# A change to a kernel

A Trainium2 kernel in Tile. Each change is traced through the code before it is run; then its result is given, and at the end why.

## The inputs

From the reference program:

~~~python
D_MODEL = 1024
BATCH = 1
SEQ = 256
DEPTH = 2
N_EVEN = (DEPTH + 1) // 2
N_ODD = DEPTH // 2
DN_ALPHA = (2.0 * DEPTH) ** 0.25
DN_BETA = (8.0 * DEPTH) ** -0.25
LN_EPS = 1e-5
NEG = -1e30
Q_BLOCK = 128
GM_WIDTH = D_MODEL // 2
GM_GROUPS = 4
GM_GROUP_DIM = GM_WIDTH // GM_GROUPS
GM_CHUNK = 128
MLA_HEADS = 8
MLA_NOPE = 64
MLA_ROPE = 32
MLA_V = 64
MLA_Q_RANK = D_MODEL // 4
MLA_KV_RANK = D_MODEL // 8
ROPE_BASE = 10000.0
AB_IN = 2 * GM_WIDTH + MLA_Q_RANK + MLA_KV_RANK + MLA_ROPE
AB_MIX = GM_WIDTH + MLA_HEADS * MLA_V
AB_SPLITS = (GM_WIDTH, 2 * GM_WIDTH, 2 * GM_WIDTH + MLA_Q_RANK,
             2 * GM_WIDTH + MLA_Q_RANK + MLA_KV_RANK)
NSA_HEADS = 16
NSA_GROUPS = 2
NSA_HPG = NSA_HEADS // NSA_GROUPS
NSA_DH = 64
NSA_CMP_LEN = 32
NSA_CMP_STRIDE = 16
NSA_CMP_HIDDEN = 256
NSA_SEL_LEN = 64
NSA_TOPK = 8
NSA_SEL_QBLOCK = 64
NSA_WINDOW = 512
NSA_BRANCHES = 3
NSA_KV = NSA_GROUPS * NSA_DH
C_MIX = NSA_HEADS * NSA_DH
NSA_FORCE = 1e4
MOE_GROUPS = 4
~~~

The reference program's inputs, by name, type and shape:

~~~text
x: float32 [1, 256, 1024]
positions: int32 [1, 256]
ab_w_in: float32 [1, 1024, 1440]
ab_gm_ln_g: float32 [1, 512]
ab_gm_ln_b: float32 [1, 512]
ab_gm_ws: float32 [1, 4, 128, 128]
ab_gm_bs: float32 [1, 4, 128]
ab_mla_q_norm: float32 [1, 256]
ab_mla_kv_norm: float32 [1, 128]
ab_mla_w_uq: float32 [1, 256, 768]
ab_mla_w_uk: float32 [1, 128, 512]
ab_mla_w_uv: float32 [1, 128, 512]
ab_w_o: float32 [1, 1024, 1024]
c_w_in: float32 [1, 1024, 1840]
c_cmp_pos: float32 [1, 2, 32, 64]
c_w_ck1: float32 [1, 2048, 256]
c_w_ck2: float32 [1, 256, 64]
c_w_cv1: float32 [1, 2048, 256]
c_w_cv2: float32 [1, 256, 64]
c_gate_b: float32 [1, 48]
c_w_o: float32 [1, 1024, 1024]
moe_w_rg: float32 [2, 1024, 4]
moe_b_rg: float32 [2, 4]
moe_w_re: float32 [2, 1024, 32]
moe_b_re: float32 [2, 32]
moe_w_gate: float32 [2, 32, 1024, 256]
moe_w_up: float32 [2, 32, 1024, 256]
moe_w_down: float32 [2, 32, 256, 1024]
ln1_g: float32 [2, 1024]
ln1_b: float32 [2, 1024]
ln2_g: float32 [2, 1024]
ln2_b: float32 [2, 1024]
~~~

## The kernel

This version passes the check below. Parts that the changes do not touch are left out, as marked.

~~~python
import math
from contextlib import ExitStack
from functools import partial
import numpy as np
import concourse.bass as bass
import concourse.tile as tile
from concourse import mybir
from concourse.masks import make_identity
F32 = mybir.dt.float32
F32R = mybir.dt.float32r
BF16 = mybir.dt.bfloat16
I32 = mybir.dt.int32
AF = mybir.ActivationFunctionType
ALU = mybir.AluOpType
AX = mybir.AxisListType.X
PSUM = bass.MemoryType.PSUM
SEQ, D = 256, 1024
ALPHA = float(4.0 ** 0.25)
EPS = 1e-5
NEG = -1e30
KC = D // 128
HEADS0, NOPE, ROPE = 8, 64, 32
SCALE0 = float((NOPE + ROPE) ** -0.5)
SCALE1 = 0.125
NBLK = 15
GELU_A = math.sqrt(0.044715)
GELU_B = math.sqrt(2.0 / math.pi)
NQ = 8
NR = 40
RING = 21
BUFS = (4, 4)
SM = (14, 5)
# ... lines 33 to 38 stand in the diff
         + [(f"WO{i}", 2048) for i in range(4)],
         [("KVC", 2048), ("NAT0", 1216), ("NAT1", 1472), ("KSW", 2048), ("CK0", 2048), ("CK1", 2048), ("CV0", 2048),
          ("CV1", 2048)] + [(f"Q{i}", 2048) for i in range(4)] + [(f"WO{i}", 2048) for i in range(4)])
ORDER = ("A0 P xTl P P A1 P V0 V1 U0 P U1 P xTh yTh P X P qT UQ UKV Z kT Y SG WO1 P yTl P P M M M WO3 P WO2 M  "
         "M M WO0 M M M P M M M P M P M P M M",
         "NAT1 P P NAT0 P KSW xTl xTh P P KVC P Q0 P P X Z P QA Y Q1 P P P CK0 CK1 CV1 CV0 Q2 P P QB Q3 M P M  "
         "M WO0 P M P M M WO2 M M P WO1 M WO3 M M P M M P M M M M M")
WARM = (4, 0)
W1 = (7, 0)
AUTO = (6, 7)
PV = (1,)
WP = ()
POOL = ((1, 3), (9, 10))
PLAN = dict(p=[-4.8, 1.9, 5.2, 7.3, 10.0, 15.9, 18.9, 24.2, 28.5, 36.3, 40.5, 46.0], spl=2.6, pq=0.65,
            nat=8.5, blk=[6.0, 15.5], cmp=[15.1, 17.1], key=10.2,
            net=[20.0, 20.4, 22.1, 22.5, 24.6, 25.1, 26.5], qe=2.4,
            cm=[[29.1, 30.3, 31.3, 32.3], [54.8, 55.7, 55.8, 58.4]],
            b=[22.2, 28.0, 35.7, 43.1, 50.6, 57.9, 63.5, 73.7], s=[-1.7, 0.0, 1.5], hi=1.1, ex=1.1, we=2.3,
# ... lines 57 to 71 stand in the diff
        for n in range(NBLK):
# ... lines 73 to 78 stand in the diff
    c[:, C_FRQ] = np.tile(freq, 8)
    for r in (0, 64):
        c[r:r + 32, C_FRQ + 1] = 0.25
        c[r:r + 32, C_FRQ + 2] = math.pi / 2
        c[r:r + 64, C_FRQ + 3] = 1.0
        c[r + 32:r + 48, C_FRQ + 3] = -1.0
    mask = np.where(p[:, None] >= p[None, :], 0.0, NEG)
    return c, np.concatenate([p[:, None] < p[None, :], mask], 1).astype(np.float32)
class Ring:
    def __init__(self, pool, nc, size):
        self.pool, self.nc = pool, nc
        self.items, self.tiles, self.at = [], {}, 0
        self.places = list(range(size))
    def add(self, key, src=None, cols=2048, dtype=F32):
        self.items.append((key, src, cols, dtype))
    def pump(self, upto=None):
        while self.at < len(self.items) and self.places and (upto is None or self.at < upto):
            key, src, cols, dtype = self.items[self.at]
            place = self.places.pop(0)
            t = self.pool.tile([128, 2048], dtype, name=f"ring{self.at}", tag=f"ring{place}", bufs=1)
# ... lines 99 to 104 left out
    def renew(self, key, dtype):
        place = self.tiles[key][1]
        self.renewed = getattr(self, "renewed", 0) + 1
        t = self.pool.tile([128, 2048], dtype, name=f"renewed{self.renewed}", tag=f"ring{place}", bufs=1)
        self.tiles[key] = (t, place)
    def free(self, *keys):
        self.places += [self.tiles[key][1] for key in keys]
        self.pump()
def trunk(ctx, tc, a, out):
    nc = tc.nc
    consts = ctx.enter_context(tc.tile_pool(name="consts", bufs=1))
    ringp = ctx.enter_context(tc.tile_pool(name="ring", bufs=1))
    work = ctx.enter_context(tc.tile_pool(name="work", bufs=1))
    psum = ctx.enter_context(tc.tile_pool(name="psum", bufs=1, space=PSUM))
    V, S, G, T = nc.vector, nc.scalar, nc.gpsimd, nc.tensor
    cnt = [0]
    def nm(p):
        cnt[0] += 1
        return f"{p}_{cnt[0]}"
    def w4(dt=F32):
        return work.tile([128, 1024], dt, name=nm("w4"), tag="w4", bufs=2)
    def p2(dt=F32):
        return work.tile([128, 512], dt, name=nm("p2"), tag="p2", bufs=BUFS[0])
# ... lines 128 to 131 left out
    def sm(n):
        size = 18 if n <= 18 else 64
        return work.tile([128, size], F32, name=nm("sm"), tag=f"s{size}", bufs={18: SM[0], 64: SM[1]}[size])[:, :n]
    def k1(dt=F32):
        return work.tile([128, 256], dt, name=nm("k1"), tag="k1", bufs=BUFS[1])
    def ps(tag):
        bufs = {"A": 2, "S": 2, "T": 2, "O": 1, "C": 1}[tag]
        return psum.tile([128, 512], F32, name=nm("ps" + tag), tag=tag, bufs=bufs)
    def mm(o, lhsT, rhs, start, stop):
        T.matmul(o, lhsT, rhs, start=start, stop=stop, skip_group_check=True)
    x = consts.tile([128, 2, D], F32, name="x")
    cst = consts.tile([128, C_END], F32, name="cst")
    tri = k1()
    posi = k1(I32)[:, 0:128]
# ... lines 146 to 150 left out
    ring = Ring(ringp, nc, RING)
    m0, m1, moe = a["m0"], a["m1"], a["moe"]
    pairs = [0, 0]
    def add(layer, names):
        slots = {n: (i, c) for i, (n, c) in enumerate(SLOTS[layer])}
        pre = 0
        for e in names.split():
# ... lines 158 to 165 left out
            elif e in slots:
                i, c = slots[e]
# ... lines 168 to 170 left out
        add_moe(layer, pre, 12 * len(QUADS[layer]))
        ring.add(("R", layer))
    def add_moe(l, lo, hi):
        for i in range(lo, hi):
            q = QUADS[l][i // 12]
            ring.add((l, q, i % 12), moe[l, q, i % 12])
    for l in range(2):
        add(l, ORDER[l])
    def load_router(l):
        wr[0] = work.tile([128, KC, NR], F32, name=f"wr{l}", tag="wr", bufs=1)
        nc.sync.dma_start(wr[0], a["wr"][l].rearrange("p (k n) -> p k n", k=KC))
    def first_loads():
# ... lines 183 to 189 left out
        dma(cst, a["cst"])
# ... lines 191 to 197 left out
    ident = consts.tile([128, 128], F32, name="ident")
# ... lines 199 to 207 left out
    def first_constants():
        make_identity(nc, ident)
        V.tensor_copy(idb, ident)
    def more_constants():
# ... lines 212 to 216 left out
        V.tensor_scalar(aident, ident, ALPHA, None, op0=ALU.mult)
        V.tensor_copy(maskb, tri[:, 128:256])
        V.tensor_copy(trib, tri[:, 0:128])
    def bcast_rows(o, row, n):
        for i in range(n):
            mm(o[:, i * 128:(i + 1) * 128], ident[:, row + i:row + i + 1].to_broadcast([128, 128]), vec, i == 0, True)
    def rsqrt(v, eps, scale=None):
        n = v.shape[-1]
        t, r = sm(n), sm(n)
        if scale is None:
            V.tensor_scalar(t, v, eps, None, op0=ALU.add)
        else:
            V.tensor_scalar(t, v, scale, eps, op0=ALU.mult, op1=ALU.add)
        G.tensor_tensor(r, t, mhalf[:, :n], op=ALU.pow)
        return r
    HALF = [slice(0, 512), slice(512, 1024)]
    turns = [0]
    def split(src, n, small=False, sub=None):
        if small:
            w = []
            turns[0] += 1
            for h in range(n // 512):
                w.append([quarter(small - 1, turns[0] % 2 * 2 + i) for i in range(2)] if h else (p2(F32R), p2(F32R)))
                evac_split(*w[h], src[:, HALF[h]])
# ... lines 241 to 244 left out
        S.activation(hi, src, AF.Copy)
        (sub or V).tensor_tensor(lo, src, hi.bitcast(F32), op=ALU.subtract)
        return key, (hi, lo)
    def evac_split(hi, lo, src):
        S.activation(hi, src, AF.Copy)
        V.tensor_tensor(lo, src, hi.bitcast(F32), op=ALU.subtract)
# ... lines 251 to 254 left out
    def transpose_x(h, l, t, f):
        p = ps("T")
        for i in range(4):
            k = 4 * f + i
            T.transpose(p[:, i * 128:(i + 1) * 128], x[:, t, k * 128:(k + 1) * 128], ident)
        sl = (slice(None), slice(4 * f, 4 * f + 4), slice(t * 128, (t + 1) * 128))
        p = p.rearrange("p (k n) -> p k n", k=4)
        S.activation(h[sl], p, AF.Copy)
        return lambda: V.tensor_tensor(l[sl], p, h[sl].bitcast(F32), op=ALU.subtract)
    def warm(n, tag="T"):
        if n == 0:
            return
        p = ps(tag)
# ... lines 268 to 272 left out
    class Fill:
# ... lines 274 to 283 left out
        def rest(self):
# ... lines 285 to 287 left out
    class Splits:
# ... lines 289 to 294 left out
        def ahead(self):
            if self.at < len(self.parts):
                key, c0, n, last = self.parts[self.at]
                self.ready.append(split(ring.get(key)[:, c0:c0 + n], n, self.layer + 1 if self.at in self.small else 0, G if self.at in self.pool else V))
                if last:
                    ring.free(key)
# ... lines 301 to 306 left out
        def done(self):
            key = self.out.pop(0)
            if key is not None:
                ring.free(key)
    def gelu2(o, src, n, shape=None):
        b, c = p2()[:, :n], p2()[:, :n]
        S.activation(b, src, AF.Square, scale=GELU_A)
        V.scalar_tensor_tensor(c, b, 1.0, src, op0=ALU.add, op1=ALU.mult)
        S.activation(b, c, AF.Tanh, scale=GELU_B)
# ... lines 316 to 319 left out
    def stats(src, st=None):
        if st is None:
            st = sm(12).rearrange("p (h s) -> p h s", h=2)
            for h in range(2):
                V.bn_stats(st[:, h], src[h])
        mv = sm(2)
        V.bn_aggr(mv, st)
        return mv[:, 0:1], rsqrt(mv[:, 1:2], EPS)
    def gain_bias(l):
        o = ring.get(("R", l))
        for i in range(4):
            p = ps("T")
            bcast_rows(p, 32 * l + 16 + 4 * i, 4)
            S.activation(o[:, 512 * i:512 * i + 512], p, AF.Copy)
        return o[:, 0:1024], o[:, 1024:2048]
    def router_prep(l):
        w = wr[0]
        g, b = [col[:, P_LN + 16 * l + 8 * j:P_LN + 16 * l + 8 * j + 8, None].to_broadcast([128, KC, NR]) for j in range(2)]
        t = p2()
        wb, sums = t[:, 0:KC * NR].rearrange("p (k n) -> p k n", k=KC), t[:, KC * NR:(KC + 2) * NR]
        G.tensor_tensor(wb, w, b, op=ALU.mult)
        G.tensor_tensor(w, w, g, op=ALU.mult)
        for i, v in enumerate((wb, w)):
            V.tensor_reduce(sums[:, i * NR:(i + 1) * NR], v.rearrange("p k n -> p n k"), axis=AX, op=ALU.add)
        p = ps("C")
        mm(p[:, 0:2 * NR], oneh.to_broadcast([128, 128]), sums, True, False)
        mm(p[:, 0:NR], ident[:, V_RB + l:V_RB + l + 1].to_broadcast([128, 128]), vec[:, 0:NR], False, True)
        r = work.tile([128, 2, NR], F32, name=nm("rb"), tag="rb", bufs=2)
# ... lines 348 to 354 left out
    def project(l):
        acc = [[ps("A"), ps("A")], [ps("S"), ps("S")]]
        ks = WO_ORDER[l]
        ws = Splits([((f"WO{k // 2}", l), k % 2 * 1024, 1024, k ^ 1 in ks[:j]) for j, k in enumerate(ks)], 1, SMALL, layer=l)
        ys = [y_parts(l, k) for k in range(KC)]
        held = []
        def products(t, i):
            k = ks[i]
            if i == 0:
                for h in range(2):
                    mm(acc[t][h], aident, x[:, t, HALF[h]], True, False)
            y = [part[:, t * 128:(t + 1) * 128] for part in ys[k]]
            for h in range(2):
                w = held[i][h] if i in SMALL else [part[:, HALF[h]] for part in held[i]]
                mm3(acc[t][h], y, w, False, i == KC - 1)
# ... lines 370 to 376 left out
        return acc, step, products
    def close_mixer(l, rb, acc, step, products):
        nn, nm_ = [], []
        def raw(t):
            for h in range(2):
                S.activation(x[:, t, HALF[h]], acc[t][h], AF.Copy)
            return x[:, t], *stats(acc[t])
        def affine(h, of):
            p = ps("T")
            bcast_rows(p, 32 * l + 8 * of + 4 * h, 4)
            for t in range(2):
                xs = x[:, t, HALF[h]]
                V.tensor_tensor(xs, xs, p, op=(ALU.mult, ALU.add)[of])
        affines = [partial(affine, h, of) for h in range(2) for of in range(2)]
        def normalise(t):
            n, mean, r = nn[t]
            nmr = sm(1)
            V.scalar_tensor_tensor(nmr, mean, -1.0, r, op0=ALU.mult, op1=ALU.mult)
            nm_.append(nmr)
            for h in range(2):
                S.activation(n[:, HALF[h]], n[:, HALF[h]], AF.Identity, bias=nmr, scale=r)
        def scaled(t, o):
            r, nmr = nn[t][2], nm_[t]
            lb, lg = sm(NR), sm(NR)
# ... lines 401 to 403 left out
        for j in range(AUTO[l], KC):
# ... lines 405 to 408 left out
        products(1, KC - LAG)
        o0 = logits(l, xt)
        for i in range(KC - LAG + 1, KC):
            products(1, i)
        ring.free(*[(k, l) for k in (("yTh", "yTl"), ("QA", "QB"))[l]], ("X", l))
        w32 = work.tile([128, 2, 32], F32, name=nm("w32"), tag="w32", bufs=1)
        lg0 = scaled(0, o0)
        nn.append(raw(1))
        acc2 = [[ps("A"), ps("A")], [ps("S"), ps("S")]]
        for h in range(2):
            mm(acc2[0][h], zerob, idb[:, None, :].to_broadcast([128, 4, 128]), True, False)
        warm(2)
        xt = transposed(nn[1][0], True)
        selb = work.tile([128, 2, 32], BF16, name=nm("selb"), tag="selb", bufs=1)
        weights0 = route(lg0, 0, selb, w32)
        normalise(1)
        o1 = logits(l, xt)
        for h in range(2):
# ... lines 427 to 433 stand in the diff
        warm(W1[1])
        c = P_LN + 16 * l
        xg = halves_of(w4())
        gain = col[:, c:c + 8], col[:, c + 8:c + 16]
        second = pick(dd, xg, gain)
        def rest():
# ... lines 440 to 446 stand in the diff
        for i, (t, h) in enumerate(steps):
            for t1, h1 in steps[begun:i + ahead]:
                V.scalar_tensor_tensor(x[:, t1, HALF[h1]], acc[t1][h1], mr[t1][0], g[:, HALF[h1]], op0=ALU.subtract, op1=ALU.mult)
            begun = max(begun, i + ahead)
            if i == 0:
                mean, r = mr[1]
                rest, nmr = x[:, 1, HALF[1]], sm(1)
                V.scalar_tensor_tensor(nmr, mean, -1.0, r, op0=ALU.mult, op1=ALU.mult)
                S.activation(rest, acc[1][1], AF.Identity, bias=nmr, scale=r)
                G.tensor_tensor(rest, rest, g[:, HALF[1]], op=ALU.mult)
                G.tensor_tensor(rest, rest, b[:, HALF[1]], op=ALU.add)
            V.scalar_tensor_tensor(x[:, t, HALF[h]], x[:, t, HALF[h]], mr[t][1], b[:, HALF[h]], op0=ALU.mult, op1=ALU.add)
            after(t, h)
        after(1, 1)
    def rotary():
        cs = k1()
        ang, rr, rk_, pf, pr = [t[:, i:i + 128] for t in (p2(), p2()) for i in (0, 128, 256)][:5]
        G.tensor_copy(pf, posi)
        G.tensor_scalar(ang, pf, cst[:, C_FRQ:C_FRQ + 1], None, op0=ALU.mult)
        G.tensor_scalar(rr, ang, 1.0 / (2 * math.pi), cst[:, C_FRQ + 1:C_FRQ + 2], op0=ALU.mult, op1=ALU.add)
        G.tensor_scalar(rk_, rr, 12582912.0, None, op0=ALU.add)
        G.tensor_scalar(rr, rk_, 12582912.0, None, op0=ALU.subtract)
        c1 = 6.28125
        c2 = float((np.array([2 * math.pi - c1], np.float32).view(np.uint32) & np.uint32(0xFFFFF000)).view(np.float32)[0])
        c3 = float(np.float32(2 * math.pi - c1 - c2))
# ... lines 472 to 474 left out
        G.tensor_scalar(rk_, ang, cst[:, C_FRQ + 2:C_FRQ + 3], 3.1415925, op0=ALU.add, op1=ALU.min)
        G.tensor_scalar(rr, rk_, -3.1415925, None, op0=ALU.max)
        G.memset(cs[:64], 1.0)
        def sine():
            for h in range(2):
                r = slice(64 * h, 64 * h + 64)
                S.activation(cs[64:128, 128 * h:128 * h + 128], rr[r], AF.Sin, scale=cst[r, C_FRQ + 3:C_FRQ + 4])
        return cs, sine
    def natural_rotary(cs):
        pt = ps("T")
        for t in range(2):
            T.transpose(pt[:, t * 128:(t + 1) * 128], cs[:, t * 128:(t + 1) * 128], ident)
        csn = k1()
        S.activation(csn, pt[:, :256], AF.Copy)
        return csn
    def mixer0():
        def halves(keys, width, depth=1):
            return Splits([(key, f * 2 * width, 2 * width, f == 1) for key in keys for f in range(2)], depth)
        def natural(ws, width, o):
            for i in range(4):
                w = ws.next()
                for t in range(2):
                    for kk in range(2):
                        k = 2 * i + kk
                        mm3(o[t][:, :width], (xh[:, k, t * 128:(t + 1) * 128], xl[:, k, t * 128:(t + 1) * 128]),
                            (w[0][:, kk * width:(kk + 1) * width], w[1][:, kk * width:(kk + 1) * width]), k == 0, k == KC - 1)
                    yield
                ws.done()
        pa = [ps("S"), ps("S")]
        with tc.manual_schedule():
            first_loads()
            xh = ring.get(("xTh", 0)).rearrange("p (k n) -> p k n", k=KC)
            xl = ring.get(("xTl", 0)).rearrange("p (k n) -> p k n", k=KC)
# ... lines 508 to 523 left out
        sc = w4()
        cqT = sc[:, 0:512].rearrange("p (k n) -> p k n", k=2)
        ckvT = sc[:, 512:768]
        g2 = w4().rearrange("p (t n) -> p t n", t=2)
# ... lines 528 to 536 left out
        for g in range(4):
            G.affine_select(ws[:, g], ws[:, g], pattern=[[1, 128]], compare_op=ALU.is_ge, fill=0.0, base=0,
                            channel_multiplier=-1)
        def gated():
            pv = [ps("A"), ps("A")]
# ... lines 542 to 547 left out
            pu = [ps("A"), ps("A")]
            for i in range(4):
                w = wu.next()
                for kk in range(2):
                    k = 2 * i + kk
                    for g in range(4):
# ... lines 554 to 558 left out
                        mm(o, wlo, xh[:, k], False, k == KC - 1)
                wu.done()
                if i < 2:
                    t = i
                    st, mv = sm(6), sm(2)
# ... lines 564 to 566 left out
                    V.scalar_tensor_tensor(g2[:, t], g2[:, t], mv[:, 0:1], sg[:, 0:512], op0=ALU.subtract, op1=ALU.mult)
                    V.scalar_tensor_tensor(g2[:, t], g2[:, t], r, sg[:, 512:1024], op0=ALU.mult, op1=ALU.add)
                yield
            ring.free(("xTh", 0), ("xTl", 0), "SG")
            for b in range(2):
                gelu2(ug[:, 2 * b:2 * b + 2].rearrange("p g n -> p (g n)"), pu[b], 512)
            for t in range(2):
                p = ps("C")
# ... lines 575 to 577 left out
                y = p2().rearrange("p (g n) -> p g n", g=4)
                n = slice(t * 128, (t + 1) * 128)
                V.scalar_tensor_tensor(y, p.rearrange("p (g n) -> p g n", g=4), 0.5, ug[:, :, n], op0=ALU.mult, op1=ALU.mult)
                evac_split(yh[:, 0:4, n], yl[:, 0:4, n], y)
# ... lines 582 to 584 left out
        for t in range(2):
            ss = sm(2)
            c = ug_[:, HALF[t]]
            S.activation(c[:, 0:256], pa[t][:, 0:256], AF.Square, scale=1.0 / 16.0, accum_out=ss[:, 0:1])
            S.activation(c[:, 256:384], pa[t][:, 256:384], AF.Square, scale=float(128 ** -0.5), accum_out=ss[:, 1:2])
# ... lines 590 to 593 left out
        for t in range(2):
            c, r = cl[t]
            G.memset(c[:, 384:448], 0.0)
            tmp = sm(64)
            ct, sn = csn[:, t * 128 + 64:t * 128 + 96], csn[:, t * 128 + 96:t * 128 + 128]
            V.tensor_tensor(tmp[:, 0:32], pa[t][:, 384:416], ct, op=ALU.mult)
# ... lines 600 to 607 left out
        for t in range(2):
            p = ps("T")
            for i in range(4):
                T.transpose(p[:, i * 128:(i + 1) * 128], cl[t][0][:, i * 128:(i + 1) * 128], ident)
            pt.append(p)
        rb = router_prep(0)
        for t in range(2):
            n = slice(t * 128, (t + 1) * 128)
            p = pt[t]
            for k in range(2):
                S.activation(cqT[:, k, n], p[:, k * 128:(k + 1) * 128], AF.Copy, scale=col[:, P_QN + k:P_QN + k + 1])
# ... lines 619 to 621 left out
        def qk_heads(hp):
            p = ps("S")
# ... lines 624 to 628 left out
            p = ps("C")
            mm(p[:, 0:256], ukv[:, hp * 128:(hp + 1) * 128], ckvT, True, True)
            for j in range(2):
                S.activation(kT[:64, 2 * hp + j], p[64 * j:64 * j + 64, 0:256], AF.Copy)
        def scores(hp):
            sx = [ps("S"), ps("S")]
# ... lines 635 to 641 left out
            pr, mx, nb, su, r = [quarter(0, hp % 2 * 2 + t) for t in range(2)], sm(4), sm(4), sm(4), sm(4)
            for t in range(2):
                w, e = 128 * (t + 1), slice(2 * t, 2 * t + 2)
                V.tensor_reduce(mx[:, e], sx[t][:, 0:2 * w].rearrange("p (h n) -> p h n", h=2), axis=AX, op=ALU.max)
                V.tensor_scalar(nb[:, e], mx[:, e], -SCALE0, None, op0=ALU.mult)
                for j in range(2):
                    S.activation(pr[t][:, j * w:(j + 1) * w], sx[t][:, j * w:(j + 1) * w], AF.Exp,
                                 bias=nb[:, 2 * t + j:2 * t + j + 1], scale=SCALE0, accum_out=su[:, 2 * t + j:2 * t + j + 1])
# ... lines 650 to 657 left out
            for j in range(2):
                p = ps("T")
                T.transpose(p[:, 0:128], pr[0][:, j * 128:(j + 1) * 128], ident)
                T.transpose(p[:, 128:256], pr[1][:, j * 256:j * 256 + 128], ident)
                T.transpose(p[:, 256:384], pr[1][:, j * 256 + 128:j * 256 + 256], ident)
                t = quarter(0, 6 + j)
                (S.activation(t[:, :384], p[:, :384], AF.Copy) if j == 0 else V.tensor_copy(t[:, :384], p[:, :384]))
                tt.append(t)
            yield
            o = ps("O")
# ... lines 668 to 675 left out
            p = ps("S")
# ... lines 677 to 700 left out
    def open_mixer1(acc, g, b, mr):
# ... lines 702 to 711 left out
        pn = [ps("C"), ps("O")]
# ... lines 713 to 722 left out
        late = []
# ... lines 724 to 746 left out
    def mixer1(xh, xl, pn):
# ... lines 748 to 754 left out
        out, part = {}, {}
# ... lines 756 to 842 left out
        kcs = work.tile([128, 64], F32R, name="kcs", tag="kcs", bufs=1).rearrange("p (a g n) -> p a g n", a=2, g=2)
        cmask = cst[:, C_CMP:C_CMP + 32].rearrange("p (t n) -> p t n", t=2)
        nk = work.tile([128, 2, 16], F32, name="nk", tag="nk", bufs=1)
        def cleared():
            zz = sm(64)
# ... lines 848 to 850 left out
        def second():
            pk2 = tmp["pk2"] = ps("C")
# ... lines 853 to 857 left out
        def compressed_kv():
            pk2, kf, vcc = tmp["pk2"], sm(30), sm(64)
            V.tensor_scalar(kf[0:64], pk2[0:64, 0:30], 0.5, None, op0=ALU.mult)
            S.activation(vcc[0:120], pk2[0:120, 64:128], AF.Copy)
            kfv = kf[0:64].rearrange("p (g n) -> p g n", g=2)
            for r in range(2):
                rows = slice(r * 64, r * 64 + 64)
                V.tensor_copy(kcs[rows, 0, :, 0:15], kfv)
                V.tensor_tensor(kcs[rows, 1, :, 0:15], kfv, kcs[0:64, 0, :, 0:15].bitcast(F32), op=ALU.subtract)
            V.tensor_tensor(vb, vcc[0:120, None, :].to_broadcast([120, 8, 64]),
                            cst[0:120, C_BLK:C_BLK + 8, None].to_broadcast([120, 8, 64]), op=ALU.mult)
            ring.free(("NAT1", 1))
        cm, cts = {}, {}
        def cmp_scores(hb):
            pcm = ps("C").rearrange("p (t b n) -> p t b n", t=2, b=8, n=32)
# ... lines 873 to 877 left out
        def cmp_exp(hb):
            pcm = cm[hb]
            e = cm[hb] = p2()[:, 0:240].rearrange("p (t b n) -> p t b n", t=2, b=8)
            ef = e.rearrange("p t b n -> p (t b) n")
            mx = sm(16)
# ... lines 883 to 885 left out
            V.tensor_reduce(mx, ef, axis=AX, op=ALU.max)
            V.tensor_tensor(ef, ef, mx[:, :, None].to_broadcast([128, 16, 15]), op=ALU.subtract)
            S.activation(ef, ef, AF.Exp)
        def cmp_weigh(hb):
            e = cm[hb]
            ef = e.rearrange("p t b n -> p (t b) n")
            su, fac = sm(16), sm(16)
            V.tensor_reduce(su, ef, axis=AX, op=ALU.add)
# ... lines 894 to 901 left out
        def cmp_turn(hb):
            p = ps("C")
            for t in range(2):
                T.transpose(p[0:120, t * 128:(t + 1) * 128], cm[hb][:, t].rearrange("p b n -> p (b n)"), ident)
            ct = cts[hb] = k1()
            S.activation(ct[0:120], p[0:120, 0:256], AF.Copy)
        UNITS = ((0, 0, (0, 1)), (4, 1, (0,)), (6, 1, (1,)))
        sx, pr, fc, pt, oc = {}, {}, {}, {}, {}
        def scores(c, u):
            hb, ci = divmod(c, 4)
            _, t, gs = UNITS[u]
            if u == 0:
                fc[c] = sm(8), sm(8), sm(8), sm(8)
            sx[c, u] = ps("S")
            w, n = 128 * (t + 1), 2 * len(gs)
            sv = sx[c, u].rearrange("p (g b n) -> p g b n", g=len(gs), b=2)
            for i, g in enumerate(gs):
# ... lines 919 to 922 left out
        def highest(c, u):
            i0, t, gs = UNITS[u]
            n = 2 * len(gs)
            V.tensor_reduce(fc[c][0][:, i0:i0 + n], sx[c, u].rearrange("p (a n) -> p a n", a=n), axis=AX, op=ALU.max, negate=True)
        def exps(c, u):
            i0, t, gs = UNITS[u]
# ... lines 929 to 932 left out
            for i in range(2 * len(gs)):
                S.activation(p[:, i * w:(i + 1) * w], sx[c, u][:, i * w:(i + 1) * w], AF.Exp, bias=nb[:, i0 + i:i0 + i + 1],
                             accum_out=su[:, i0 + i:i0 + i + 1])
        def weigh(c, u):
            i0, t, gs = UNITS[u]
            n, w = 2 * len(gs), 128 * (t + 1)
# ... lines 939 to 942 left out
            V.tensor_tensor(fac[:, e].rearrange("p (g b) -> p g b", b=2), rs[:, e].rearrange("p (g b) -> p g b", b=2),
                            gv[:, t, 1:3, gs[0]:gs[-1] + 1, c].rearrange("p b g -> p g b"), op=ALU.mult)
# ... lines 945 to 950 left out
        def turn(c, j):
            g, b = divmod(j, 2)
            p = pt[c, j] = ps("T")
            T.transpose(p[:, 0:128], pr[c, 0][:, (2 * g + b) * 128:(2 * g + b + 1) * 128], ident)
            T.transpose(p[:, 128:256], pr[c, 1 + g][:, b * 256:b * 256 + 128], ident)
            T.transpose(p[:, 256:384], pr[c, 1 + g][:, b * 256 + 128:b * 256 + 256], ident)
        def turned(c, j):
            p = pt[c, j]
            t = pt[c, j] = quarter(1, 6 + j) if j < 2 else spare[:, 512 * j - 1024:512 * j - 512]
            (V.tensor_copy if j in PV else lambda o, i: S.activation(o, i, AF.Copy))(t[:, :384], p[:, :384])
        def apply(c, j):
            g, b = divmod(j, 2)
            if j == 0:
                oc[c] = ps("O")
# ... lines 965 to 972 left out
        def mixed(c):
            evac_split(*y_parts(1, c), oc[c][:, 0:256])
# ... lines 975 to 988 left out
        for f, t in zip((hidden, gathered, gelu_1, gelu_2, gelu_3, second, compressed_kv), Z["net"]):
# ... lines 990 to 993 left out
        for c in range(8):
            at(Z["p"][4 + c] + Z["qe"], queries, c)
            b = Z["b"][c]
            for u in range(3):
# ... lines 998 to 1000 left out
                at(t + Z["ex"], exps, c, u)
# ... lines 1002 to 1012 left out
        ring.free(("Y", 1), ("Z", 1))
        ring.renew(("X", 1), F32R)
    iota0, iota1 = cst[:, C_IOTA:C_IOTA + 32], cst[:, C_IOTA + 1:C_IOTA + 33]
    def bc(v, *shape):
        return v.to_broadcast([128, *shape])
    def transposed(n, act=False):
        xt = w4().rearrange("p (k n) -> p k n", k=KC)
        for f in range(2):
            p = ps("T")
            for i in range(4):
                k = 4 * f + i
                T.transpose(p[:, i * 128:(i + 1) * 128], n[:, k * 128:(k + 1) * 128], ident)
            dst = xt[:, 4 * f:4 * f + 4].rearrange("p k n -> p (k n)")
            (S.activation(dst, p, AF.Copy) if act or f == 0 else V.tensor_copy(dst, p))
        return xt
    def logits(l, xt):
        o = ps("C")[:, 0:NR]
        for k in range(KC):
            mm(o, xt[:, k], wr[0][:, k], k == 0, k == KC - 1)
        return o
    def route(o, t, selb, w32):
        buf = work.tile([128, 192], F32, name=nm("rt"), tag="rt", bufs=2)
        at = [0]
# ... lines 1036 to 1038 left out
        ix = work.tile([128, 16], mybir.dt.uint32, name=nm("ix"), tag="ix", bufs=2)
# ... lines 1040 to 1043 left out
        V.tensor_tensor(ne, iota0[:, 0:4], bc(ix[:, 0:1], 4), op=ALU.not_equal)
        V.scalar_tensor_tensor(em.rearrange("p (g e) -> p g e", g=4), bc(ne[:, :, None], 4, 8), NEG,
# ... lines 1046 to 1049 left out
        V.tensor_tensor(oh, bc(iota0[:, None, :], 2, 32), bc(ix[:, 8:10, None], 2, 32), op=ALU.is_equal)
        V.tensor_tensor(selb[:, t], oh[:, 0], oh[:, 1], op=ALU.add)
        def weights():
            at[0] = 117
            ng, ge, gs, d, p12, w = b(1), b(4), b(1), b(1), b(2), b(32)
            V.tensor_scalar(ng, gm[:, 0:1], -1.0, None, op0=ALU.mult)
            S.activation(ge, o[:, 0:4], AF.Exp, bias=ng, accum_out=gs)
            V.tensor_tensor(d, em8[:, 1:2], em8[:, 0:1], op=ALU.subtract)
            S.activation(d, d, AF.Exp)
            den = b(1)
            V.scalar_tensor_tensor(den, d, 1.0, gs, op0=ALU.add, op1=ALU.mult)
            V.reciprocal(den, den)
            V.tensor_scalar(p12[:, 0:1], den, 0.5, None, op0=ALU.mult)
            V.scalar_tensor_tensor(p12[:, 1:2], den, 0.5, d, op0=ALU.mult, op1=ALU.mult)
# ... lines 1064 to 1072 stand in the diff
        mm(p[:, 0:32], trib, selb[:, 0], False, False)
        mm(p[:, 32:64], trib, selb[:, 1], False, True)
# ... lines 1075 to 1105 stand in the diff
    def places(q, rt, base, new=None):
        dd = (new or p2)()
        rk = rt[0][:, :, 4 * q:4 * q + 4, None]
        if isinstance(base, float):
            at = C_IOTA + 1 - int(base)
            V.tensor_tensor(dd[:, 0:256].rearrange("p (t e s) -> p t e s", t=2, e=4), rk.to_broadcast([128, 2, 4, 32]),
                            cst[:, None, None, at:at + 32].to_broadcast([128, 2, 4, 32]), op=ALU.is_equal)
            return dd
        for t in range(2):
            V.scalar_tensor_tensor(dd[:, t * 128:(t + 1) * 128].rearrange("p (e s) -> p e s", e=4),
                                   rk[:, t].to_broadcast([128, 4, 32]), base,
                                   iota1[:, None, :].to_broadcast([128, 4, 32]), op0=ALU.add, op1=ALU.is_equal)
        return dd
    def pick(d, xg, gain=None):
        def half(f):
            p = [ps("T")] * 2 if gain is None else [ps("T"), ps("T")]
            for i in range(4):
                k = 4 * f + i
                for t in range(2):
                    mm(p[i // 2][:, i * 128:(i + 1) * 128], x[:, t, k * 128:(k + 1) * 128], d[:, t * 128:(t + 1) * 128], t == 0, t == 1)
            dst = xg[f]
            if gain is None:
                (S.activation(dst, p[0], AF.Copy) if f == 0 else V.tensor_copy(dst, p[0]))
                return
            for i in range(4):
                k = 4 * f + i
                n = slice(i * 128, (i + 1) * 128)
                if i // 2:
                    V.tensor_scalar(dst[:, n], p[1][:, n], gain[0][:, k:k + 1], gain[1][:, k:k + 1], op0=ALU.mult, op1=ALU.add)
                else:
                    S.activation(dst[:, n], p[0][:, n], AF.Identity, scale=gain[0][:, k:k + 1], bias=gain[1][:, k:k + 1])
        half(0)
        return lambda: half(1)
    def back(q, rt, dd, tr):
        d, dw = dd[:, 0:256], (p2() if dd.shape[1] == 256 else dd[:, 256:512])[:, 0:256]
        V.tensor_tensor(dw.rearrange("p (t e s) -> p t e s", t=2, e=4), d.rearrange("p (t e s) -> p t e s", t=2, e=4),
                        rt[1][:, :, 4 * q:4 * q + 4, None].to_broadcast([128, 2, 4, 32]), op=ALU.mult)
        p = ps(tr)
        for t in range(2):
            T.transpose(p[:, t * 128:(t + 1) * 128], d[:, t * 128:(t + 1) * 128], ident)
        for t in range(2):
            mm(p[:, 256:257], dw[:, t * 128:(t + 1) * 128], oneh, t == 0, t == 1)
        dt = k1(F32R)
        S.activation(dt, p[:, 0:256], AF.Copy)
        wsl = work.tile([128, 1], F32, name=nm("wsl"), tag="wsl", bufs=4)
        V.tensor_copy(wsl, p[:, 256:257])
# ... lines 1152 to 1163 stand in the diff
                late[0].pop(0)()
                if k == KC - 1:
                    late[0].pop(0)()
            slot = ring.get((l, q, k))
            for (xg, _, _), p in zip(gs, hp):
# ... lines 1169 to 1176 stand in the diff
            gs = [late[1]()]
        hs = []
        for (_, _, wsl), p in zip(gs, hp):
            e = p2()
            e, h = e[:, 0:256], e[:, 256:512]
            S.activation(e, p[:, 0:256], AF.Tanh, scale=0.5)
            V.scalar_tensor_tensor(e, e, 1.0, p[:, 0:256], op0=ALU.add, op1=ALU.mult)
            V.scalar_tensor_tensor(h, e, wsl, p[:, 256:512], op0=ALU.mult, op1=ALU.mult)
            hs.append((e, h))
        res = nxt() if nxt is not None else None
        hts = []
        for ht, h in hs:
            p = ps(tr)
            for f in range(2):
                T.transpose(p[:, f * 128:(f + 1) * 128], h[:, f * 128:(f + 1) * 128], ident)
            S.activation(ht, p[:, 0:256], AF.Copy)
            hts.append(ht)
        halves_ = [(0, 512, (8, 9)), (512, 1024, (10, 11))]
        if q == QUADS[l][-1]:
            halves_[1:] = [(512, 768, (10,)), (768, 1024, (11,))]
        st = [sm(18).rearrange("p (h s) -> p h s", h=3) for _ in range(2)] if last else None
        mr = []
        for i, (c0, c1, slots) in enumerate(halves_):
            yp, n = [ps("T")[:, :c1 - c0] for _ in gs], c1 - c0
            for f in range(2):
                slot = ring.get((l, q, slots[f % len(slots)]))
                for p, ht in zip(yp, hts):
# ... lines 1204 to 1210 stand in the diff
                    y = p2(F32R)
                    y = y[:, 0:256], y[:, 256:512]
                    evac_split(*y, p[:, c - c0:c - c0 + 256])
                    for part in y:
                        for t in range(2):
                            mm(acc[t][c // 512][:, c % 512:c % 512 + 256], dt[:, t * 128:(t + 1) * 128], part, False, False)
            if last:
                for t in range(2):
                    V.bn_stats(st[t][:, i], acc[t][c0 // 512][:, c0 % 512:c0 % 512 + n])
        if last:
            return [stats(None, s) for s in st]
# ... lines 1222 to 1231 stand in the diff
                    for h in range(2):
                        mm(acc[t][h], aident, x[:, t, HALF[h]], False, False)
            if i == 1 and l == 0:
# ... lines 1235 to 1241 stand in the diff
    for l in range(2):
        p = project(l)
        for j in range(AUTO[l]):
            p[1](j)
        with tc.manual_schedule():
            m = close_mixer(l, *m, *p)
        acc, gb, gs, rb1 = moe_layer(l, *m)
# ... lines 1249 to 1255 stand in the diff
                ln2(acc, *gb, mr, lambda t, h: nc.sync.dma_start(o[:, t, HALF[h]], x[:, t, HALF[h]]), 2)
                return
            m = open_mixer1(acc, *gb, mr)
        mixer1(*m)
        m = (rb1,)
def pack(i):
    z = lambda *s: np.zeros(s, np.float32)
    f = lambda k: np.asarray(i[k])
    def rows(w):
        return w.reshape(-1, 128, w.shape[-1]).transpose(1, 0, 2)
    m0 = z(12, 128, 2048)
    w = f("ab_w_in")[0]
    u, v, a = rows(w[:, 0:512]), rows(w[:, 512:1024]), rows(w[:, 1024:1440])
# ... lines 1269 to 1273 left out
    m0[4] = np.concatenate([uq, uq[..., 80:96], uq[..., 64:80]], -1).reshape(128, -1)
# ... lines 1275 to 1282 left out
    m1[0] = np.stack([kc, vc], 1).reshape(128, -1)
    nat = np.concatenate([vs, vw, rows(w[:, 1792:1840])], -1)
# ... lines 1285 to 1287 left out
    m1[3] = np.stack([ks, kw], 1).reshape(128, -1)
# ... lines 1289 to 1294 left out
    moe = np.empty((2, NQ, 12, 128, 2048), np.float32)
    gu = moe[:, :, 0:8].reshape(2, NQ, 8, 128, 4, 2, 256)
    for j, k in enumerate(("moe_w_gate", "moe_w_up")):
        gu[..., j, :] = f(k).reshape(2, NQ, 4, 8, 128, 256).transpose(0, 1, 3, 4, 2, 5)
    moe[:, :, 0:8] = gu.reshape(2, NQ, 8, 128, 2048)
    dn = f("moe_w_down").reshape(2, NQ, 4, 2, 128, 2, 512).transpose(0, 1, 5, 3, 4, 2, 6)
    moe[:, :, 8:12] = dn.reshape(2, NQ, 4, 128, 2048)
    for l in range(2):
        q = QUADS[l][-1]
        dn = f("moe_w_down")[l, 4 * q:4 * q + 4, :, 512:].reshape(4, 2, 128, 2, 256)
        moe[l, q, 10:12] = dn.transpose(3, 2, 0, 1, 4).reshape(2, 128, 2048)
# ... lines 1306 to 1317 left out
    col[:, P_QN:P_QN + 2] = f("ab_mla_q_norm")[0].reshape(2, 128).T
    col[:, P_KVN] = f("ab_mla_kv_norm")[0]
    col[:, P_POS:P_POS + 32] = f("c_cmp_pos")[0].reshape(2, 16, 2, 64).transpose(2, 3, 0, 1).reshape(128, 32)
    for l in range(2):
        for j, k in enumerate(("ln1_g", "ln1_b")):
            c = P_LN + 16 * l + 8 * j
            col[:, c:c + 8] = f(k)[l].reshape(8, 128).T
    cst, tri = constants()
# ... lines 1326 to 1328 left out
    return {"x": f("x"), "pos": f("positions"), "m0": m0, "m1": m1, "moe": moe, "vec": vec, "col": col,
            "wr": np.ascontiguousarray(wr).reshape(2, 128, KC * NR), "cst": cst, "tri": tri}
def kernel(**inputs):
    import concourse.bacc as _bacc
    from concourse.bass_utils import run_bass_kernel_spmd as _run
    arrays = {f"in_{k}": np.ascontiguousarray(v) for k, v in pack(inputs).items()}
# ... lines 1335 to 1337 left out
    out = nc.dram_tensor("out", (1, SEQ, D), F32, kind="ExternalOutput").ap()
# ... lines 1339 to 1342 left out
~~~

## The check

Each version is built for the chip and then run in the instruction-level simulator with its race detector on. The run must end, and the outputs must be finite and agree with the reference within bounds. A version can fail by a data race, a semaphore race, a deadlock, NaN or inf, wrong values, a read of memory that it has not written, or a refusal by the build. The simulator fills memory that was never written with NaN and refuses most reads of bytes that still belong to an earlier tile. Tile gives a tile its slot at its first write; tiles of one tag take their slots in the order in which the code first writes them, while other ready work may be reordered; a deadlock over slots is found when the kernel is built. The race detector takes semaphore waits and drains, with what follows from them, as order. Queue order serves between TensorE's matmuls and transposes, except in the row-tile case below; on another engine it does not order a compute instruction's write after an earlier compute instruction's read, whatever the distance. It also counts as data races, when nothing orders them, two engines on one PSUM bank and 32-partition quadrant, reads included; two matmuls from different row tiles of one tiling mode into one bank and quadrant; and two Pool instructions in which different Q7 cores both read or both write the same 16 partitions, the cores being counted from each operand's start partition. A wait on an engine's compute instruction covers its earlier compute instructions. Most reads of SBUF or PSUM bytes last written under another tensor's name are refused, padding included.

## Change 1, to the kernel above

~~~diff
--- before.py
+++ after.py
@@ -33,6 +33,7 @@
 STATIC_CHUNKS = ([1, 1, 1, 1, 1, 1, 1, 1], [1, 1, 1, 1, 1, 1, 2, 2])
 QUADS = ([0, 1, 2, 3, 4, 5, 6, 7], [0, 4, 6, 7, 1, 2, 5, 3])
 LAG = 2
+OVERFLOW_AT = 6
 W3 = (7, 6)
 SMALL = (0, 2, 4, 6)
 SLOTS = ([("A0", 1664), ("A1", 1664), ("V0", 2048), ("V1", 2048), ("UQ", 2048), ("UKV", 1536), ("U0", 2048), ("U1", 2048)]
@@ -57,15 +58,15 @@
             t=[5.0, 5.3, 6.6, 8.4], cp=0.4, av=1.0, ca=10.1, ev=10.8,
             dt=[0, 2.9, 0, 5.7, 0.0, -0.7, 0.1, 0.9])
 WO_ORDER = ([4, 5, 6, 0, 1, 2, 3, 7], [0, 1, 2, 3, 4, 5, 6, 7])
-C_IOTA, C_THR, C_SEL, C_CMP, C_BLK, C_FRQ, C_END = np.cumsum(
-    [0, 65, 7, 30, 32, 8, 4]).tolist()
+C_IOTA, C_THR, C_SEL, C_CMP, C_BLK, C_FRQ, C_CAP, C_END = np.cumsum(
+    [0, 65, 7, 30, 32, 8, 4, 16]).tolist()
 V_GMG, V_GMB, V_GMS, V_RB, V_GATE = 64, 68, 72, 76, 78
 P_QN, P_KVN, P_POS, P_LN, P_END = 0, 2, 3, 35, 67
 def constants():
     c = np.zeros((128, C_END), np.float32)
     p = np.arange(128)
     c[:, C_IOTA:C_IOTA + 65] = np.arange(65)
-    c[:, C_THR:C_THR + 7] = 32.0 * np.arange(1, 8)
+    c[:, C_THR:C_THR + 7] = 32.0 * np.arange(7)
     for m in range(30):
         c[:, C_SEL + m] = (p % 32) == m
     for t in range(2):
@@ -73,6 +74,8 @@
             c[:, C_CMP + t * 16 + n] = (t * 128 + p) >= 16 * n + 31
     for b in range(8):
         c[:, C_BLK + b] = 0.5 * ((p // NBLK) == b)
+    for l in range(2):
+        c[:, C_CAP + 8 * l:C_CAP + 8 * l + 8] = 32.0 * np.array(STATIC_CHUNKS[l])
     half = ROPE // 2
     freq = np.exp(np.float32(-math.log(10000.0)) * np.arange(half, dtype=np.float32)
                   / np.float32(half)).astype(np.float32)
@@ -427,7 +430,7 @@
             mm(acc2[1][h], zerob, idb[:, None, :].to_broadcast([128, 4, 128]), True, False)
         warm(W1[0])
         weights1 = route(scaled(1, o1), 1, selb, w32)
-        rk, ct, counts = rank(selb)
+        rk, ct, counts = rank(l, selb)
         rt = rk, w32, ct
         dd = places(0, rt, 0.0, k1)
         counts()
@@ -440,7 +443,7 @@
             weights0()
             weights1()
             return (xg, *back(0, rt, dd, "O"))
-        return rt, acc2, (xg, [second] + affines, rest, (weights0, weights1), gain)
+        return rt, acc2, (xg, [second] + affines, rest)
     def ln2(acc, g, b, mr, after, ahead=1):
         steps = [(0, 0), (0, 1), (1, 0)]
         begun = 0
@@ -1064,9 +1067,9 @@
             V.tensor_scalar(w, oh[:, 0], p12[:, 0:1], None, op0=ALU.mult)
             V.scalar_tensor_tensor(w32[:, t], oh[:, 1], p12[:, 1:2], w, op0=ALU.mult, op1=ALU.add)
         return weights
-    def rank(selb):
+    def rank(l, selb):
         rk = work.tile([128, 2, 32], F32, name=nm("rk"), tag="rk", bufs=1)
-        ct = work.tile([128, 8], I32, name=nm("ct"), tag="ct", bufs=1)
+        ct = work.tile([128, 1], I32, name=nm("ct"), tag="ct", bufs=1)
         p = ps("T")
         mm(p[:, 32:64], oneb, selb[:, 0], True, False)
         mm(p[:, 64:96], oneb, selb[:, 0], False, False)
@@ -1075,31 +1078,65 @@
         mm(p[:, 64:96], oneb, selb[:, 1], False, True)
         V.scalar_tensor_tensor(rk, p[:, 0:64].rearrange("p (t e) -> p t e", t=2), 1.0, selb, op0=ALU.add, op1=ALU.mult)
         def counts():
-            with nc.allow_low_precision("counts"):
-                V.tensor_reduce(ct, p[:, 64:96].rearrange("p (q e) -> p q e", q=8), axis=AX, op=ALU.max)
+            most, over = sm(17), sm(7)
+            V.tensor_reduce(most[:, 0:8], p[:, 64:96].rearrange("p (q e) -> p q e", q=8), axis=AX, op=ALU.max)
+            V.tensor_tensor(most[:, 8:16], most[:, 0:8], cst[:, C_CAP + 8 * l:C_CAP + 8 * l + 8], op=ALU.subtract)
+            V.tensor_reduce(most[:, 16:17], most[:, 8:16], axis=AX, op=ALU.max)
+            V.tensor_tensor(over, bc(most[:, 16:17], 7), cst[:, C_THR:C_THR + 7], op=ALU.is_gt)
+            with nc.allow_low_precision("chunks"):
+                V.tensor_reduce(ct, over, axis=AX, op=ALU.add)
         return rk, ct, counts
-    def overflow(l, q, rt, acc, before=(), gain=None):
-        n0 = STATIC_CHUNKS[l][q]
-        ct = rt[2]
-        count = nc.values_load(ct[0:1, q:q + 1], min_val=0, max_val=SEQ,
-                               skip_runtime_bounds_check_because="the tokens of one expert")
-        with tc.If(count > 32 * n0):
-            for f in before:
-                f()
-            base = work.tile([128, 1], F32, name=nm("base"), tag="base", bufs=1)
-            V.memset(base, -32.0 * n0)
-            cf, ex = sm(1), sm(7)
-            nx = work.tile([128, 1], I32, name=nm("nx"), tag="nx", bufs=1)
-            V.tensor_copy(cf, ct[:, q:q + 1])
-            V.tensor_tensor(ex, bc(cf, 7), cst[:, C_THR:C_THR + 7], op=ALU.is_gt)
-            with nc.allow_low_precision("chunks"):
-                V.tensor_reduce(nx, ex, axis=AX, op=ALU.add)
-            n = nc.values_load(nx[0:1, 0:1], min_val=0, max_val=7,
-                               skip_runtime_bounds_check_because="a sum of seven zeros and ones")
-            with tc.For_i(n0, n + 1):
-                g = gather(q, rt, base, "O", gain)
-                experts(l, q, [g], acc, False, False, "O")
+    def overflow(l, rt, acc):
+        n = nc.values_load(rt[2][0:1, 0:1], min_val=0, max_val=7,
+                           skip_runtime_bounds_check_because="a sum of seven zeros and ones")
+        with tc.If(n > 0):
+            base = work.tile([128, 2], F32, name=nm("base"), tag="base", bufs=1)
+            for i in range(2):
+                V.memset(base[:, i:i + 1], -32.0 * (i + 1))
+            with tc.For_i(0, n), tc.manual_schedule():
+                for q in range(NQ):
+                    i = STATIC_CHUNKS[l][q] - 1
+                    more(l, q, gather(q, rt, base[:, i:i + 1], "O"), acc)
                 V.tensor_scalar(base, base, -32.0, None, op0=ALU.add)
+    def more(l, q, g, acc):
+        xg, dt, wsl = g
+        def piece(k, j):
+            w = p2()
+            nc.sync.dma_start(w, moe[l, q, k][:, j * 512:(j + 1) * 512])
+            return w
+        p = ps("C")
+        for k in range(KC):
+            for j in range(4):
+                mm(p[32 * j:32 * j + 32], xg[k // 4][:, k % 4 * 128 + 32 * j:k % 4 * 128 + 32 * j + 32], piece(k, j),
+                   k == 0, k == KC - 1)
+        e, ht = p2(), k1()
+        e, h = e[:, 0:256], e[:, 256:512]
+        S.activation(e, p[:, 0:256], AF.Tanh, scale=0.5)
+        V.scalar_tensor_tensor(e, e, 1.0, p[:, 0:256], op0=ALU.add, op1=ALU.mult)
+        V.scalar_tensor_tensor(h, e, wsl, p[:, 256:512], op0=ALU.mult, op1=ALU.mult)
+        p = ps("T")
+        for f in range(2):
+            T.transpose(p[:, f * 128:(f + 1) * 128], h[:, f * 128:(f + 1) * 128], ident)
+        S.activation(ht, p[:, 0:256], AF.Copy)
+        for c0 in (0, 512):
+            yp = ps("T")
+            for f in range(2):
+                for j in range(4):
+                    hf = ht[:, f * 128 + 32 * j:f * 128 + 32 * j + 32]
+                    o = yp[32 * j:32 * j + 32]
+                    if c0 and q == QUADS[l][-1]:
+                        for i in range(2):
+                            mm(o[:, i * 256:(i + 1) * 256], hf, piece(10 + i, j)[:, f * 256:(f + 1) * 256],
+                               f == 0 and i == 0, f == 1)
+                    else:
+                        mm(o, hf, piece((8, 10)[c0 // 512] + f, j), f == 0, f == 1)
+            for c in range(c0, c0 + 512, 256):
+                y = p2(F32R)
+                y = y[:, 0:256], y[:, 256:512]
+                evac_split(*y, yp[:, c - c0:c - c0 + 256])
+                for part in y:
+                    for t in range(2):
+                        mm(acc[t][c // 512][:, c % 512:c % 512 + 256], dt[:, t * 128:(t + 1) * 128], part, False, False)
     def gathers(l, rt, q):
         n = STATIC_CHUNKS[l][q]
         return [gather(q, rt, -32.0 * c, "O" if n == 1 else "T") for c in range(n)]
@@ -1152,12 +1189,12 @@
         return dt, wsl
     def halves_of(t):
         return t[:, HALF[0]], t[:, HALF[1]]
-    def gather(q, rt, base, tr, gain=None):
+    def gather(q, rt, base, tr):
         dd = places(q, rt, base)
-        xg = halves_of(w4()) if isinstance(base, float) else (p2(), p2())
-        pick(dd, xg, gain)()
+        xg = halves_of(w4())
+        pick(dd, xg)()
         return xg, *back(q, rt, dd, tr)
-    def experts(l, q, gs, acc, last, stream, tr, nxt=None, late=None):
+    def experts(l, q, gs, acc, last, tr, nxt=None, late=None):
         hp = [ps("CO"[i]) for i in range(len(gs))]
         for k in range(KC):
             if late and k >= KC // 2:
@@ -1169,8 +1206,7 @@
                 for j in range(4):
                     mm(p[32 * j:32 * j + 32], xg[k // 4][:, k % 4 * 128 + 32 * j:k % 4 * 128 + 32 * j + 32],
                        slot[:, j * 512:(j + 1) * 512], k == 0, k == KC - 1)
-            if stream:
-                ring.free((l, q, k))
+            ring.free((l, q, k))
             if last:
                 warm(WARM[0], "O")
         if late:
@@ -1204,7 +1240,7 @@
                     for j in range(4):
                         c = j * 512 + (f * n if n < 512 else 0)
                         mm(p[32 * j:32 * j + 32], ht[:, f * 128 + 32 * j:f * 128 + 32 * j + 32], slot[:, c:c + n], f == 0, f == 1)
-                if stream and (f or len(slots) == 2):
+                if f or len(slots) == 2:
                     ring.free((l, q, slots[f % len(slots)]))
             for p, (_, dt, _) in zip(yp, gs):
                 for c in range(c0, c1, 256):
@@ -1222,10 +1258,11 @@
         return res
     def moe_layer(l, rt, acc, begun):
         rb = None
-        gs, late = [(begun[0], None, None)], begun[1:3]
+        gs, late = [(begun[0], None, None)], begun[1:]
         for i, q in enumerate(QUADS[l][:-1]):
-            overflow(l, q, rt, acc, *(() if i else begun[3:]))
-            gs = experts(l, q, gs, acc, False, True, "O" if STATIC_CHUNKS[l][q] == 1 else "T",
+            if i == OVERFLOW_AT:
+                overflow(l, rt, acc)
+            gs = experts(l, q, gs, acc, False, "O" if STATIC_CHUNKS[l][q] == 1 else "T",
                          lambda: gathers(l, rt, QUADS[l][i + 1]), None if i else late)
             if i == 0:
                 for t in range(2):
@@ -1235,7 +1272,6 @@
                 load_router(1)
             if i == 2 and l == 0:
                 rb = router_prep(1)
-        overflow(l, QUADS[l][-1], rt, acc)
         return acc, gain_bias(l), gs, rb
     o = out.rearrange("b (t p) d -> p (b t) d", p=128)
     m = mixer0()
@@ -1249,7 +1285,7 @@
         tc.no_sync_barrier()
         with tc.manual_schedule():
             q = QUADS[l][-1]
-            mr = experts(l, q, gs, acc, True, True, "O" if STATIC_CHUNKS[l][q] == 1 else "T")
+            mr = experts(l, q, gs, acc, True, "O" if STATIC_CHUNKS[l][q] == 1 else "T")
         tc.no_sync_barrier()
         with tc.manual_schedule():
             if l == 1:
~~~

### Trace

1. Hunks in order.
- `OVERFLOW_AT = 6`: new constant.
- `C_CAP` adds 16 columns to `cst`; `C_END` goes from 146 to 162.
- `C_THR` becomes 0, 32, ..., 192.
- The `C_CAP` columns hold 32 × `STATIC_CHUNKS[l]`.
- `rank(l, selb)`; `close_mixer` returns a triple.
- `ct` shrinks to [128, 1]; `counts` takes `sm(17)` (tag s18) and `sm(7)`.
- `overflow` becomes one `If` per layer, with a `For_i(0, n)` over all 8 quads and `base` [128, 2].
- New `more`: DMA into `p2` tiles, PSUM tags C and T, `k1`, accumulation into `acc`.
- `gather` always takes `w4` and loses `gain`.
- `experts` loses `stream` and always frees ring slots.
- `moe_layer` calls `overflow` at i = 6 only; the final call is removed.

2. Constants. The cumsum gives C_FRQ = 142, C_CAP = 146, C_END = 162. `constants()` and the `cst` tile both use `C_END`, and `dma(cst, a["cst"])` fills the whole tile. Growth is 64 bytes per partition. The total cannot be formed from the printed lines.

3. `counts`. `most[:, 0:8]` is the largest expert count per quad, `most[:, 8:16]` subtracts the capacity, and `most[:, 16]` is the largest excess. Excess 0 gives n = 0, since 0 > 0 is false. Excess 1 to 32 gives n = 1, and excess 33 gives n = 2. The worst case is 256 − 32 = 224, which exceeds all seven thresholds, so n = 7 covers 224 tokens. The capacity is indexed by q, as in `gathers`. Each column of `most` is written before it is read, and only the first reduce reads PSUM. `counts()` runs directly after `places`, before `pick` takes T tiles.

4. Chunk bases. A static chunk c uses base −32c. For a quad with one static chunk the first overflow base is −32, which is `base[:, 0]`. For two static chunks it is −64, which is `base[:, 1]`. Each trip subtracts 32 from both columns. With `rk` + base == `iota1` (1..32), trip 0 picks ranks 33..64 or 65..96. Quads without excess get an all-zero `d`, so `dt` is zero and they add zeros to `acc`.

5. Gain. The old call passed `gain` only at i = 0, before the affines had run. The affines are in `late[0]` and are popped in the first `experts` call, once at each of k = 4..7 plus one extra at k = 7: 5 pops for `[second]` and 4 affines. `weights0` and `weights1` run in `rest`. At i = 6 both `x` and `w32` are final, so an ungained `pick` is the right form.

6. Which tiles are live across the new `If`? At i = 6, `gs` comes from the previous `experts` call, whose `nxt` is `gathers(l, rt, QUADS[l][6])`. Layer 0 gives q = 6 with `STATIC_CHUNKS[0][6]` = 1. Layer 1 gives `QUADS[1][6]` = 5 with `STATIC_CHUNKS[1][5]` = 1. So one group is held: one `w4` tile, one `k1` tile (`dt`) and one `wsl` tile. All were written before the `If` and are read after it.

7. Does `w4` (bufs=2) suffice? The held `xg` keeps one slot. The loop takes eight `w4` tiles in turn through the other slot. Tile q+1 is first written by the copies in `pick`, and tile q is last read by the first 32 matmuls of `more`, which the code writes earlier. One free slot serves, provided a new tile takes any free slot of the tag; the lines that allocate are not printed. The old overflow avoided this by using `(p2(), p2())`. The position i = 6 avoids i = 2 and 3 of layer 1, where quads 6 and 7 hold both `w4` slots.

8. `k1` (bufs=4). The held `dt`, the loop's `dt` and `ht` make three. The `dd` from `places(0, rt, 0.0, k1)` was last read in `rest`. `wsl` (bufs=4) holds two live tiles.

9. `p2` (bufs=4). In `gather`, `dd` is 512 wide, so `back` uses `dd[:, 256:512]` for `dw`, and `dd` is dead after `back`. Each `piece` is read by a single matmul and then released. The e/h tile dies at the transposes. The down pieces and `y` tiles rotate, and no `p2` tile waits on a later one. `p2()` is F32 and the `ring.add` default is F32, so the sync-queue DMA does not cast. The Trainium skill, "DMA: Bandwidth & Descriptors", confines casting to the GpSimd queue.

10. PSUM slots. `acc` holds both A and both S banks. C has bufs=1: the previous `hp` died at its h product, and the next `experts` takes C after the `If`. O has bufs=1 and is taken in `back` and released by the copies to `dt` and `wsl`. T has bufs=2: `[ps("T")] * 2` is one tile per half of `pick`, then one transpose tile and two `yp` tiles follow in sequence. No held group owns a PSUM tile.

11. Up projection. Output `p[32j:32j+32]` has 512 columns, K = 128, and `start` at k = 0. The Trainium skill, "PSUM — Partial Sum Buffer", states that a first matmul clears bits over the bank only on the quadrants it writes. The four j groups lie in separate quadrants and do not disturb each other. All use 128 rows, so they are column tiles and no row-tile conflict arises.

12. Down projection, ordinary quad. Slot 8+f (or 10+f) has layout (expert, 512 columns) for row half f and column half c0, from the transpose (0, 1, 5, 3, 4, 2, 6). `piece(8+f, j)` is therefore expert j, rows f.

13. Down projection, last quad with c0 = 512. `dn.transpose(3, 2, 0, 1, 4)` gives slot 10+i for column quarter i, with layout (expert, f, 256). `piece(10+i, j)[:, f*256:...]` is correct.
Flags for quadrant j: at f=0, i=0, `start` clears the bank × quadrant bits and writes columns 0:256. At f=0, i=1, there is no start, the bits are clear, and columns 256:512 are overwritten. At f=1 both halves accumulate. Other quadrants' starts leave these bits alone. All 128 × 512 values of `yp` are written before `evac_split` reads them.

14. Accumulation into `acc`. The banks were started with `zerob` matmuls over 512 columns, and `more` adds with `start` False. The matmuls of the last `experts` call follow in TensorE queue order, and its `bn_stats` on VectorE waits for them. `evac_split` has ScalarE read `yp` and then VectorE read it with `hi` as its other input, so VectorE waits on ScalarE through `hi`. The next ScalarE copy on the same bank is ordered by Tile's same-bank serialisation.

15. Removed blocks. The old overflow called `ring.get` without freeing; the new one does not touch the ring. Every remaining `experts` call had `stream` True, so the frees are unchanged. Fifteen of the sixteen calls vanish, and with them their `If` boundaries. Data dependences between quads remain tracked per tile. `ct` (bufs=1) of layer 1 is written after layer 0's `values_load`, with a whole mixer in between.

16. Builder matters. `tc.manual_schedule()` inside `For_i` is new. Whether it is accepted there, the Trainium skill does not say. Each trip issues about 8 × 50 DMAs, and the loop back edge resets the semaphores.

17. Weighing. No printed line yields a certain fault. The riskiest new access is the `w4` tile inside the loop while the held `xg` keeps the other of two slots. It is closed by `OVERFLOW_AT = 6`, where exactly one group is held in both layers. The remaining risks are a slot deadlock or a build refusal around the manual schedule in the loop. The forecast is that the version passes.

Verdict before the run: it passes the check (chance of passing: 72 in 100).

### Result

The version deadlocked.

~~~text
DeadlockException: Deadlock detected!
Tile w4_266_2114 (needed by I-2093, BassTileConditionalBlock from kernel.py::1092) is waiting for a slot of tag 'w4' of pool 'work' (bufs=2); only 1 of that tag's slots is held (by w4_251_1997), but this control-flow block can't start until as many are free as its body uses.
Tile ring131_3886 (needed by I-3887, InstDMACopy from kernel.py::103) is waiting for a slot of tag 'ring1' of pool 'ring' (bufs=1); all of that tag's slots are held by ring110_1821.
Tile ring132_3892 (needed by I-3893, InstDMACopy from kernel.py::103) is waiting for a slot of tag 'ring20' of pool 'ring' (bufs=1); all of that tag's slots are held by ring111_1827.
Tile ring133_3898 (needed by I-3899, InstDMACopy from kernel.py::103) is waiting for a slot of tag 'ring3' of pool 'ring' (bufs=1); all of that tag's slots are held by ring112_1833.
Tile ring135_3909 (needed by I-3910, InstDMACopy from kernel.py::103) is waiting for a slot of tag 'ring18' of pool 'ring' (bufs=1); all of that tag's slots are held by ring114_1845.
Tile ring138_3925 (needed by I-3926, InstDMACopy from kernel.py::103) is waiting for a slot of tag 'ring13' of pool 'ring' (bufs=1); all of that tag's slots are held by ring117_1920.
Tile ring140_3978 (needed by I-3979, InstDMACopy from kernel.py::103) is waiting for a slot of tag 'ring14' of pool 'ring' (bufs=1); all of that tag's slots are held by ring119_1947.
If the tiles on a line above must be live at the same time, raise bufs= for their tag or give some of them another tag.
  line 1375, in kernel: with tile.TileContext(nc) as tc, ExitStack() as ctx:
~~~

## Trying a fix

The first message line says that the conditional block wants more `w4` slots than remain: bufs=2, and `w4_251_1997` holds one. That is the group which `experts` at i = 5 gathers through `nxt` and which is read only after `overflow` at i = 6. The body writes eight `w4` tiles in turn, and the block needs both slots free before it starts, although one tile is live at a time. So block and holder wait on each other; the single call with `halves_of(w4())` set this off. The ring lines likely follow from it. The held `dt` (tag k1, 16 tiles in the body, bufs=4) and `wsl` (8, bufs=4) invite the same refusal. This repair carries no group across the block; changing only `xg` would leave those two.

~~~diff
--- before.py
+++ after.py
@@ -1263,6 +1263,7 @@
             if i == OVERFLOW_AT:
                 overflow(l, rt, acc)
+                gs = gathers(l, rt, q)
             gs = experts(l, q, gs, acc, False, "O" if STATIC_CHUNKS[l][q] == 1 else "T",
-                         lambda: gathers(l, rt, QUADS[l][i + 1]), None if i else late)
+                         None if i + 1 == OVERFLOW_AT else lambda: gathers(l, rt, QUADS[l][i + 1]), None if i else late)
             if i == 0:
                 for t in range(2):
~~~

At i = 5 `nxt` is None, so no `w4`, `k1` or `wsl` tile of a group lives across the `If`; the group for i = 6 is gathered after it. Both `w4` slots are then free, and `p2`, C, O and T hold nothing that is read later. No space is added. What remains is a fault inside the loop that the deadlock hid, such as a race over the DMA pieces or trouble with the manual schedule. Passing is more likely than not. Chance of passing: 70 in 100.

The patched version passed the check.

The run confirms that the block builds once no gathered group is held over it; the patched version was not run on a chip. The patch cures the fault and keeps the change whole. It gives up the gathering for i = 6 inside the `experts` call of i = 5. Whether `dt` and `wsl` would have blocked too was not tested alone. For `w4` alone, the branch on `isinstance(base, float)` in `gather` is another place to mend.

## Why change 1 failed

The rule that decides the case comes from the message: a control-flow block "can't start until as many are free as its body uses". Reuse in turn inside the body does not lower that need to the single tile that is live.

Before the change, `halves_of(w4()) if isinstance(base, float) else (p2(), p2())` kept the tag out of the block, so a group could be held across it.

On a chip. The build stops while the instructions are being ordered, so no program exists and nothing reaches a chip.

The trace in hindsight. Step 7 examined the right tag and closed it wrongly: "One free slot serves, provided a new tile takes any free slot of the tag". It assumed that tiles inside an `If` rotate through whatever is free, as in straight-line code. The same step noted "The old overflow avoided this by using `(p2(), p2())`", and the diff removes exactly that branch. Step 17 then called the risk "closed by `OVERFLOW_AT = 6`", which bounds the held groups at one but does not bring them to none.

Step 8 rests on the same assumption for `k1` and `wsl`, each with one slot held; the patched version holds neither across the block.

Step 15 miscounts: sixteen calls become two, so fourteen vanish, not fifteen. Step 16's doubt falls: the patched version keeps `tc.manual_schedule()` inside `For_i`.

To carry over. When a change makes the body of a control-flow block such as `tc.If` allocate from a pool tag, list the tiles of that tag written before the block and read in it or after it. The block needs its body's slots free at entry, so a body that creates several tiles of the tag cannot be assumed to rotate through the one slot left.
